# A change to a kernel

A Trainium2 kernel in Tile. Each change is traced through the code before it is run; then its result is given, and at the end why.

## The inputs

From the reference program:

~~~python
D_MODEL = 1024
BATCH = 1
SEQ = 512
DEPTH = 2
GRID_W = 64
CTX_LEN = 256
HEAD_DIM = 64
D_A = D_MODEL // 2
D_B = D_MODEL // 4
D_C = D_MODEL // 4
D_MIX = D_A + D_B + D_C
H_A = D_A // HEAD_DIM
H_B = D_B // HEAD_DIM
H_C = D_C // HEAD_DIM
D_IN = 2 * D_A + 2 * D_B + D_C
CHUNK = 128
CONV_W = 4
CONV_LEFT = 2
RG_C = 8.0
D_FF = -(-(8 * D_MODEL) // (3 * 256)) * 256
N_MOD = 6
DEEPNORM_ALPHA = (2 * DEPTH) ** 0.25
DEEPNORM_BETA = (8 * DEPTH) ** -0.25
LN_EPS = 1e-6
POS_BASE = 10000.0
kernel_name = "hybrid_rglru_chunkmlp_fourier_dit"
_drawn_inputs = setup_inputs
def setup_inputs(seed: int = 0) -> dict:
    key = jax.random.key(seed)
    ks = jax.random.split(key, 26)
    f32 = jnp.float32
    def nrm(k, shape, s):
        return jax.random.normal(k, shape, f32) * s
    a0 = jax.random.uniform(ks[13], (DEPTH, 2, D_A), f32, 0.9, 0.999)
    return {
        "x": nrm(ks[0], (BATCH, SEQ, D_MODEL), 1.0),
        "c": nrm(ks[1], (BATCH, D_MODEL), 1.0),
        "ctx": nrm(ks[2], (BATCH, CTX_LEN, D_MODEL), 1.0),
        "c_ctx": nrm(ks[3], (D_MODEL,), 1.0),
        "w_mod": nrm(ks[4], (DEPTH, D_MODEL, N_MOD * D_MODEL), 0.5 * D_MODEL ** -0.5),
        "b_mod": nrm(ks[5], (DEPTH, N_MOD * D_MODEL), 0.02),
        "w_in": nrm(ks[6], (DEPTH, D_MODEL, D_IN), D_MODEL ** -0.5),
        "conv_w": nrm(ks[7], (DEPTH, CONV_W, D_A), CONV_W ** -0.5),
        "conv_b": nrm(ks[8], (DEPTH, D_A), 0.02),
        "lru_wa": nrm(ks[9], (DEPTH, 2, H_A, HEAD_DIM, HEAD_DIM), HEAD_DIM ** -0.5),
        "lru_ba": nrm(ks[10], (DEPTH, 2, D_A), 0.02),
        "lru_wx": nrm(ks[11], (DEPTH, 2, H_A, HEAD_DIM, HEAD_DIM), HEAD_DIM ** -0.5),
        "lru_bx": nrm(ks[12], (DEPTH, 2, D_A), 0.02),
        "lru_lam": jnp.log(a0) - jnp.log1p(-a0),
        "sg_ws": nrm(ks[14], (DEPTH, H_B, CHUNK, CHUNK), CHUNK ** -0.5),
        "sg_b": 1.0 + nrm(ks[15], (DEPTH, H_B, CHUNK), 0.02),
        "fourier_w": nrm(ks[16], (DEPTH, H_C, HEAD_DIM, HEAD_DIM), HEAD_DIM ** -0.5),
        "g_mix": 1.0 + nrm(ks[17], (DEPTH, D_MIX), 0.02),
        "w_out": nrm(ks[18], (DEPTH, D_MIX, D_MODEL), DEEPNORM_BETA * D_MIX ** -0.5),
        "ln1_g": 1.0 + nrm(ks[19], (DEPTH, D_MODEL), 0.02),
        "ln1_b": nrm(ks[20], (DEPTH, D_MODEL), 0.02),
        "w_up": nrm(ks[21], (DEPTH, D_MODEL, 2 * D_FF), D_MODEL ** -0.5),
        "w_down": nrm(ks[22], (DEPTH, D_FF, D_MODEL), DEEPNORM_BETA * D_FF ** -0.5),
        "ln2_g": 1.0 + nrm(ks[23], (DEPTH, D_MODEL), 0.02),
        "ln2_b": nrm(ks[24], (DEPTH, D_MODEL), 0.02),
    }
def setup_inputs(seed=0):
    import zlib
    import numpy as np
    out = dict(_drawn_inputs(seed))
    spreads = {}
    factors = {'ctx': 8.0,
     'c_ctx': 5.732,
     'b_mod': 4.161,
     'conv_b': 8.0,
     'lru_wa': 4.763,
     'lru_ba': 48.364,
     'lru_bx': 8.0,
     'sg_b': 57.838,
     'g_mix': 23.301}
    for name, (base, spread) in spreads.items():
        noise = np.random.default_rng([zlib.crc32(name.encode()), seed]).standard_normal(out[name].shape)
        drawn = base * np.exp(spread * noise) if base else spread * noise
        out[name] = __import__('jax').numpy.asarray(drawn.astype(out[name].dtype))
    for name, factor in factors.items():
        out[name] = (out[name] * factor).astype(out[name].dtype)
    return out
~~~

## The kernel

This version passes the check below. Parts that the changes do not touch are left out, as marked.

~~~python
import math
from contextlib import ExitStack
import numpy as np
import concourse.bass as bass
import concourse.tile as tile
from concourse import mybir
from concourse._compat import with_exitstack
F32 = mybir.dt.float32
F32R = mybir.dt.float32r
AF = mybir.ActivationFunctionType
ALU = mybir.AluOpType
AX = mybir.AxisListType
P = 128
D = 1024
SEQ = 512
CTX = 256
DEPTH = 2
KC = D // P
NC_T = CTX // P
NL_T = SEQ // P
NT = NC_T + NL_T
TOK = CTX + SEQ
D_A = 512
MA = D_A // P
D_IN = 1792
D_FF = 2816
NFF = D_FF // P
N_MOD = 6
GRID_W = 64
HEAD = 64
EPS = 1e-6
ALPHA = (2 * DEPTH) ** 0.25
EPS_X = EPS * ALPHA * ALPHA
ARENA = 51200
GRAN = 128
AGE = 30
LRU_LAG = 20
LOAD_AGE = 30
FF_GROUPS = ((0, 4), (4, 8), (8, 12), (12, 17), (17, 22))
OUT_ORDER = (0, 1, 2, 3, 4, 5, 6, 7)
MIX_MODS = ((4, 5, 6, 8, 7, 9), ())
BETWEEN = 2
START_RESERVE = 11000
MIX_RESERVE = (12000, 9000)
STEPS = ("feaekZeeppzssz6ssgpgpsssVvvsvUuuumgmcLccw7RmtgmmDm", "faeekeeZpsspszzcsppVcssvsvgULuDsugwgtg")
PARAMS_AT = 5
NEXT_AT = {6: 0, 7: 2, 9: 1, 10: 3, 12: 6, 13: 7, 15: 8, 16: 9, 18: 4, 19: 5}
class Heap:
    def __init__(self, n):
        self.n = n // GRAN
        self.used = [False] * self.n
        self.freed = [-1000.0] * self.n
        self.clock = 0.0
    def alloc(self, cols, must=True, age=AGE):
        need = -(-cols // GRAN)
        best = None
# ... lines 57 to 81 left out
    def free(self, slot, lag):
        s, need = slot[0] // GRAN, slot[1]
        for i in range(s, s + need):
            assert self.used[i]
            self.used[i] = False
            self.freed[i] = self.clock + lag
    def free_cols(self):
        return GRAN * (self.n - sum(self.used))
class Buf:
    def __init__(self, k, cols, must=True, age=AGE):
        self.k = k
        self.cols = cols
        self.slot = k.heap.alloc(cols, must, age)
    def ap(self, dt=F32):
        return self.k.placed(self.slot[0], self.cols, dt)
    @property
    def f(self):
        return self.ap()
    @property
    def r(self):
        return self.ap(F32R)
    def free(self, lag=0):
        self.k.heap.free(self.slot, lag)
        self.slot = None
class TensorEngine:
    def __init__(self, tc, heap):
        self.tc, self.heap, self.fixed, self.prev = tc, heap, False, None
    def _emit(self, f, *args, **kw):
        i = f(*args, **kw)
        if self.fixed and self.prev is not None:
            self.tc.add_manual_dep(
                i.ins, self.prev.ins.name, mybir.DependencyInfo(mybir.DependencyClass.NoSync, mybir.DependencyReason.DATA), reason="order of the products"
            )
        self.prev = i
        return i
    def matmul(self, out, lhsT, rhs, **kw):
        n = math.prod(rhs.shape[1:]) * (1 if rhs.dtype == F32R else 4) / 2400
        self.heap.clock += n / 4 if "tile_position" in kw else n
        return self._emit(self.tc.nc.tensor.matmul, out, lhsT, rhs, **kw)
    def transpose(self, *args, **kw):
        self.heap.clock += 0.1
        return self._emit(self.tc.nc.tensor.transpose, *args, **kw)
class Unit:
    def __init__(self, name, cols, load, scale=None, zero=False, raw=False):
        self.name, self.cols, self.load, self.scale, self.zero, self.raw = name, cols, load, scale, zero, raw
        self.low = self.high = None
        self.is_split = False
class Kernel:
    def __init__(self, ctx, tc, t):
        self.tc, self.nc, self.t = tc, tc.nc, t
        self.cp = ctx.enter_context(tc.tile_pool(name="consts", bufs=1))
        self.ps = ctx.enter_context(tc.tile_pool(name="psum", bufs=1, space=bass.MemoryType.PSUM))
        self.heap = Heap(ARENA)
        self.pe = TensorEngine(tc, self.heap)
        self.places = {}
        self.small_n = 0
    def placed(self, col, cols, dt):
        key = (col, cols, dt)
        if key not in self.places:
            name = f"{'f' if dt == F32 else 'r'}_{col}_{cols}"
            self.places[key] = self.nc.alloc_sbuf_tensor_at(name, [P, cols], dt, offset=self.t["arena"] + 4 * col)
        return self.places[key][:, :]
    def buf(self, cols):
        return Buf(self, cols)
    def psum_big(self):
        return self.ps.tile([P, 1024], F32, tag="mm", name="mm", bufs=3)
    def psum_aux(self):
        return self.ps.tile([P, 512], F32, tag="aux", name="aux", bufs=2)
    def small(self, cols):
        n = self.small_n % 24
        self.small_n += 1
        return self.smalls[:, n * 24 : n * 24 + cols]
    def mm(self, out, lh, rh, first, last):
        nc = self.nc
        (lH, lL), (rH, rL) = lh, rh
        self.pe.matmul(out, lH, rH, start=first, stop=False)
        self.pe.matmul(out, lH, rL, start=False, stop=False)
        self.pe.matmul(out, lL, rH, start=False, stop=last)
    def tt(self, eng, out, a, b, op):
        return eng.tensor_tensor(out=out, in0=a, in1=b, op=op)
    def split(self, h, low, src, eng="act", sub=None):
        if eng == "act":
            i = self.nc.scalar.activation(h, src, AF.Copy)
        else:
            i = self.nc.vector.tensor_copy(h, src)
        self.tt(sub or self.nc.vector, low, src, h.bitcast(F32), ALU.subtract)
        return i
    def behind(self, insts, firsts):
        for i in insts:
            for f in firsts:
                self.tc.add_manual_dep(
                    i.ins, f.ins.name, mybir.DependencyInfo(mybir.DependencyClass.NoSync, mybir.DependencyReason.DATA), reason="activation tables"
                )
    def in_turn(self, insts):
        self.behind(insts, self.turn)
        self.turn = insts
    def rstd(self, out, var, scale, eps):
        n = var.shape[-1]
        v = self.small(n)
        self.nc.vector.tensor_scalar(out=v, in0=var, scalar1=scale, scalar2=eps, op0=ALU.mult, op1=ALU.add)
        self.nc.gpsimd.tensor_tensor(out=out, in0=v, in1=self.neghalf[:, 0:n], op=ALU.pow)
    def pump(self, reserve):
        while self.next_load < len(self.units):
            u = self.units[self.next_load]
            if self.next_load - self.next_use >= self.depth:
                break
            owed = sum(v.cols for v in self.units[self.next_use : self.next_load] if not (v.raw or v.is_split))
            if self.heap.free_cols() < reserve + u.cols + self.owe * owed:
                break
            b = Buf(self, u.cols, must=False, age=LOAD_AGE) if u.cols else None
            if b is not None and b.slot is None:
                break
            self._load(u, b)
    def _load(self, u, b):
        u.low = b
        if u.zero:
            self.nc.gpsimd.memset(b.f, 0.0)
        u.load(b.f if b is not None else None)
        self.next_load += 1
    def _split(self, u, must=True):
        if u.is_split or u.raw or u.low is None:
            return
        b = Buf(self, u.cols, must)
        if b.slot is None:
            return
        u.is_split = True
        u.high = b
        if u.scale is None:
            self.split(u.high.r, u.low.r, u.low.f, self.weng, self.wsub)
        else:
            u.scale(u)
    def use(self, name):
        i = self.next_use
        u = self.units[i]
        assert u.name == name, (u.name, name)
        while self.next_load <= i:
            v = self.units[self.next_load]
            self._load(v, Buf(self, v.cols) if v.cols else None)
        self._split(u)
        self.next_use += 1
        for j in range(i + 1, min(i + 1 + self.ahead, self.next_load)):
            v = self.units[j]
            if self.heap.free_cols() >= v.cols + self.reserve:
                self._split(v, False)
        self.pump(self.reserve)
        return u
    def use_all(self, names):
        return [self.use(n) for n in names]
    def drop(self, u):
        u.low.free()
        if u.high is not None:
            u.high.free()
    def consts(self):
        nc, t, cp = self.nc, self.t, self.cp
        self.cst = cp.tile([P, 3 * P], F32, tag="cst", name="cst")
# ... lines 237 to 239 left out
        self.neghalf = cp.tile([P, 8], F32, tag="neghalf", name="neghalf")
        nc.vector.memset(self.neghalf, -0.5)
        self.ones = cp.tile([P, P], F32, tag="ones", name="ones")
        nc.vector.memset(self.ones, 1.0)
        self.smalls = cp.tile([P, 24 * 24], F32, tag="smalls", name="smalls")
        self.sel = cp.tile([P, 2, P], F32R, tag="sel", name="sel")
        self.onesr = cp.tile([P, P], F32R, tag="onesr", name="onesr")
        self.Xb = [self.buf(D) for _ in range(NT)]
        self.X = [b.f for b in self.Xb]
        self.XTb = [[self.buf(n * D) for n in (NC_T, NL_T)] for _ in range(2)]
        self.XTv = [[b.r.rearrange("p (t k n) -> p t k n", k=KC, n=P) for b in bs] for bs in self.XTb]
        self.stc = cp.tile([P, KC, 32], F32, tag="stc", name="stc")
        self.modT = cp.tile([P, 4, KC, 2], F32, tag="modT", name="modT")
        self.par = cp.tile([P, P], F32, tag="par", name="par")
        self.spl = cp.tile([P, 2, 8], F32, tag="spl", name="spl")
    def XT(self, a, b):
        s, o = (0, 0) if b <= NC_T else (1, NC_T)
        assert a >= o
        return tuple(v[s][:, a - o : b - o] for v in self.XTv)
    def lhs_tok(self, t_i, k):
        return tuple(x[:, 0, k, :] for x in self.XT(t_i, t_i + 1))
    def rhs_tok(self, a, b, k):
        return tuple(x[:, :, k, :] for x in self.XT(a, b))
# ... lines 263 to 276 left out
    def selectors(self):
        nc, t = self.nc, self.t
        sl = self.buf(2 * P)
        nc.sync.dma_start(out=sl.f, in_=t["k_sel"])
        nc.vector.tensor_copy(self.sel.rearrange("p s n -> p (s n)"), sl.f)
        nc.vector.tensor_copy(self.onesr, self.ones)
        sl.free()
    def load_tokens(self):
        nc, t = self.nc, self.t
        for i in range(NC_T):
            nc.sync.dma_start(out=self.X[i], in_=t["ctx"][0, i * P : (i + 1) * P, :])
        nc.gpsimd.dma_start(out=self.posr.f[0:8, :], in_=t["k_posr"])
        nc.gpsimd.dma_start(out=self.pos.f[:, 0:512], in_=t["k_posc"])
        for i in range(NL_T):
            nc.sync.dma_start(out=self.X[NC_T + i], in_=t["x"][0, i * P : (i + 1) * P, :])
    def first_tokens(self):
        nc = self.nc
        self.rawb = self.buf(NT * D)
        self.raw = self.rawb.f.rearrange("p (k t n) -> p k t n", k=KC, n=P)
        st = []
# ... lines 297 to 317 left out
        return part
    def first_cols(self, ti, st):
        nc = self.nc
        if ti % 2 == 0:
            n = self.normal(self.X[ti], st)
        else:
            n = self.buf(D)
            nc.vector.tensor_scalar(out=n.f, in0=self.X[ti], scalar1=st[0], scalar2=st[1], op0=ALU.subtract, op1=ALU.mult)
        ps = self.psum_big()
        for k in range(KC):
            self.pe.transpose(ps[:, k * P : (k + 1) * P], n.f[:, k * P : (k + 1) * P], self.ident)
        nc.scalar.activation(self.raw[:, :, ti, :], ps.rearrange("p (k n) -> p k n", n=P), AF.Copy)
        n.free()
    def first_mod(self, ks):
        nc = self.nc
        for k in ks:
            for s, a, b in ((1, 0, NC_T), (0, NC_T, NT)):
                y = self.raw[:, k, a:b, :]
                nc.vector.tensor_scalar(
                    out=y, in0=y, scalar1=self.modT[:, 1, k, s : s + 1], scalar2=self.modT[:, 0, k, s : s + 1], op0=ALU.mult, op1=ALU.add
                )
                H, L = (x[:, :, k, :] for x in self.XT(a, b))
                nc.scalar.activation(H, y, AF.Copy)
                self.tt(nc.vector if s == 0 else nc.gpsimd, L, y, H.bitcast(F32), ALU.subtract)
    def first_proj(self, u, ps, ks):
        w = tuple(b.r.rearrange("p (k n) -> p k n", n=P) for b in (u.high, u.low))
        for k in ks:
            for a, b in ((0, NC_T), (NC_T, NT)):
                self.mm(ps[:, 256 + a * P : 256 + b * P], tuple(x[:, k, :] for x in w), self.rhs_tok(a, b, k), k == 0, k == KC - 1)
    def head(self, part):
        ka, kb = range(0, KC // 2), range(KC // 2, KC)
        parts = [part, self.mod_part(0, 2)]
# ... lines 350 to 353 left out
        us, ps = [], []
        def first(m):
            us.append(self.use(f"in0.a{m}"))
            ps.append(self.psum_big())
            self.first_proj(us[m], ps[m], ka)
        first(0)
        parts = [self.mod_part(0, 1)]
# ... lines 361 to 372 left out
    def params(self, l):
        self.params_cols(l)
        self.softplus()
    def params_cols(self, l):
        nc = self.nc
        u = self.use(f"par{l}")
        rows = u.low.f
        ps = self.psum_aux()
        self.pe.transpose(ps[:, 0:104], rows[0:104, :], self.ident[0:104, 0:104])
        nc.vector.tensor_copy(self.par[:, 0:104], ps[:, 0:104])
        self.drop(u)
# ... lines 384 to 389 left out
        nc.scalar.activation(s, a, AF.Sigmoid, scale=-1.0)
# ... lines 391 to 401 left out
    def mlp_mods(self, l):
        at = {1: [(l, 10)], 2: [(l, 11)]}
        if l == 0:
            at.update({f: [(1, blk)] for f, blk in NEXT_AT.items()})
        halves = {}
        for f, mods in at.items():
            for m, blk in mods:
                for i in range(2):
                    halves.setdefault(f + i, []).append((m, blk, i))
        return halves
# ... lines 412 to 414 left out
        us = self.use_all([f"mod{l}.{blk}.{q}" for q in range(4)])
# ... lines 416 to 424 left out
    def mod_part(self, l, blk):
        ps = self.mod_block(l, blk)
        b = self.buf(512)
        self.nc.scalar.activation(b.f, ps, AF.Copy)
        return b
# ... lines 430 to 457 left out
    def mod_streams(self, m, blk):
        return 2 if m == 0 or blk < 4 else 1
# ... lines 460 to 500 left out
    def bcast_row(self, out, src):
        self.nc.sync.dma_start(out=out, in_=src.partition_broadcast(P))
    def gate_rows(self, l, j, ctx_too):
        bs = [self.buf(D) for _ in range(2 if ctx_too else 1)]
        for b in bs:
            self.bcast_row(b.f, self.t["b_mod"][l][j * D : (j + 1) * D])
        return bs, [b.f for b in bs]
    def ln_stats(self, x, eps, scale=None):
        nc = self.nc
        st = self.small(12).rearrange("p (c s) -> p c s", s=6)
        for c in range(2):
            nc.vector.bn_stats(out=st[:, c, :], in_=x[:, c * 512 : (c + 1) * 512])
        return self.ln_end(st, eps, scale)
    def ln_end(self, st, eps, scale=None):
        nc = self.nc
        mv = self.small(4)
        nc.vector.bn_aggr(out=mv[:, 0:2], in_=st)
        self.rstd(mv[:, 2:3], mv[:, 1:2], 1.0, eps)
        r = mv[:, 2:3]
        if scale is not None and scale != 1.0:
            nc.vector.tensor_scalar(out=mv[:, 3:4], in0=r, scalar1=scale, scalar2=None, op0=ALU.mult)
            r = mv[:, 3:4]
        return mv[:, 0:1], r
    def normal(self, x, stats=None):
        nc = self.nc
        mu, r = stats or self.ln_stats(x, EPS_X)
        n = self.buf(D)
        nm = self.small(4)[:, 0:1]
        nc.vector.scalar_tensor_tensor(out=nm, in0=mu, scalar=-1.0, in1=r, op0=ALU.mult, op1=ALU.mult)
        nc.scalar.activation(n.f, x, AF.Identity, bias=nm, scale=r)
        return n
    def modulate(self, ti, n, slot, eng):
        nc = self.nc
        s = 1 if ti < NC_T else 0
        for g in range(2):
# ... lines 536 to 547 left out
            H, L = (x[:, 0].rearrange("p k n -> p (k n)")[:, c] for x in self.XT(ti, ti + 1))
# ... lines 549 to 551 left out
        n.free()
    def post_ln(self, ti, st, g, b, last):
        nc = self.nc
        x = self.X[ti]
        mu, r = self.ln_end(st, EPS, None if last else ALPHA)
        for c in (slice(0, 512), slice(512, 1024)) if last else (slice(0, 1024),):
            n = self.buf(D)
            nc.vector.scalar_tensor_tensor(out=n.f[:, c], in0=x[:, c], scalar=mu, in1=g[:, c], op0=ALU.subtract, op1=ALU.mult)
            nc.vector.scalar_tensor_tensor(out=x[:, c], in0=n.f[:, c], scalar=r, in1=b[:, c], op0=ALU.mult, op1=ALU.add)
            n.free()
            if last:
                nc.sync.dma_start(out=self.t["out"][0, (ti - NC_T) * P : (ti - NC_T + 1) * P, c], in_=x[:, c])
    def ends(self, tiles, project, m, rows, slot, fill, cuts, done):
# ... lines 565 to 568 left out
        def run(n):
            for _ in range(min(n, len(fill))):
                fill.pop(0)()
        def mod(i):
            if 0 <= i and not last:
                ti = tiles[i]
                self.modulate(ti, ns.pop(ti), slot, nc.vector if i > len(tiles) - 3 else nc.gpsimd)
# ... lines 576 to 593 left out
        run(len(fill))
    def parts(self, names, chunks, early):
        us, ps = self.use_all(names[:early]), []
        def piece(j, i):
            if j == len(us):
                us.append(self.use(names[j]))
            if i == 0:
                ps.append(self.psum_big())
            a, b = chunks[i]
            w = tuple(x.r.rearrange("p (k n) -> p k n", n=P) for x in (us[j].high, us[j].low))
            for k in range(KC):
                self.mm(ps[j][:, 256 + a * P : 256 + b * P], tuple(x[:, k, :] for x in w), self.rhs_tok(a, b, k), k == 0, k == KC - 1)
            if i == len(chunks) - 1:
                self.drop(us[j])
        order = [(j, i) for i in range(len(chunks)) for j in range(early)]
        n = len(order) - early
        order = order[:n] + [(j, i) for i in range(len(chunks) - 1) for j in range(early, len(names))] + order[n:]
        order += [(j, len(chunks) - 1) for j in range(early, len(names))]
        return [lambda j=j, i=i: piece(j, i) for j, i in order], ps
    def ln_rows(self, l, which, last):
        bs = [self.buf(D), self.buf(D)]
        g, bb = (b.f for b in bs)
        self.bcast_row(g, self.t[f"ln{which}_g"][l])
        self.bcast_row(bb, self.t[f"ln{which}_b"][l])
        if not last:
            self.nc.gpsimd.tensor_scalar(out=bb, in0=bb, scalar1=ALPHA, scalar2=0.0, op0=ALU.mult, op1=ALU.add)
        return bs, g, bb
    def chan_proj(self, u, lo):
        ps = self.psum_big()
        w = tuple(b.r.rearrange("p (k n) -> p k n", n=P) for b in (u.high, u.low))
        for a, b in ((0, NC_T), (NC_T, NT)):
            if a * P >= lo:
                o = ps[:, 256 + a * P : 256 + b * P]
                for k in range(KC):
                    self.mm(o, tuple(x[:, k, :] for x in w), self.rhs_tok(a, b, k), k == 0, k == KC - 1)
        return ps
    def conv(self, m, ps):
        nc, par = self.nc, self.par
        w = lambda k: par[:, 48 + k * 4 + m : 49 + k * 4 + m]
        xc = self.buf(TOK)
        nc.scalar.activation(xc.f, ps[:, 256:1024], AF.Identity, bias=par[:, 64 + m : 65 + m], scale=w(2))
        for k in (0, 1, 3):
            for a, b in ((0, 256), (256, 768)):
                o0, o1 = a + max(0, 2 - k), b - max(0, k - 2)
                i0 = 256 + o0 + k - 2
                o = xc.f[:, o0:o1]
                nc.vector.scalar_tensor_tensor(out=o, in0=ps[:, i0 : i0 + o1 - o0], scalar=w(k), in1=o, op0=ALU.mult, op1=ALU.add)
        return [xc]
    def conv_split(self, cv):
        xh, xl = self.buf(TOK), self.buf(TOK)
        self.split(xh.r, xl.r, cv[0].f)
        cv += [xh, xl]
# ... lines 646 to 707 left out
    def rms(self, y):
        nc = self.nc
        j = self.buf(256)
        ss = self.small(4)
        nc.scalar.activation(j.f, y, AF.Square, accum_out=ss[:, 0:1])
        j.free()
        self.rstd(ss[:, 1:2], ss[:, 0:1], 1.0 / 256, EPS)
        nc.vector.tensor_scalar(out=y, in0=y, scalar1=ss[:, 1:2], scalar2=None, op0=ALU.mult)
    def put_group(self, y, ti, k):
        n = y.shape[-1] // P
        ps = self.psum_aux()
        for q in range(n):
            self.pe.transpose(ps[:, q * P : (q + 1) * P], y[:, q * P : (q + 1) * P], self.ident)
        H, L = (x[:, :, k : k + 2, :] for x in self.XT(ti, ti + n // 2))
        src = ps[:, 0 : n * P].rearrange("p (t k n) -> p t k n", k=2, n=P)
        self.nc.scalar.activation(H, src, AF.Copy)
        self.nc.vector.tensor_tensor(out=L, in0=src, in1=H.bitcast(F32), op=ALU.subtract)
    def split_psum(self, h, low, src):
        self.nc.scalar.activation(h, src, AF.Copy)
        self.nc.vector.tensor_tensor(out=low, in0=src, in1=h.bitcast(F32), op=ALU.subtract)
    def fourier_maps(self, l):
        u = self.use(f"fw{l}")
        wf = u.low.f
        bd = [self.buf(512), self.buf(512)]
        ps = self.psum_aux()
        for k in range(2):
            for c, mat in enumerate((self.c64, self.s64)):
                self.pe.matmul(ps[:, k * 256 + c * P : k * 256 + (c + 1) * P], mat, wf[:, k * P : (k + 1) * P], start=True, stop=True)
        self.split_psum(bd[0].r, bd[1].r, ps)
        self.drop(u)
        return bd
    def gating_maps(self, l):
        u = self.use(f"sg{l}")
        ws = [self.buf(512), self.buf(512)]
        ps = self.psum_aux()
        for h in range(4):
            self.pe.transpose(ps[:, h * P : (h + 1) * P], u.low.f[:, h * P : (h + 1) * P], self.ident)
        self.split_psum(ws[0].r, ws[1].r, ps)
        self.drop(u)
        return ws
    def fourier_in(self, u, lo):
        pz = self.chan_proj(u, lo)
        self.drop(u)
        zt = (self.buf(TOK), self.buf(TOK))
        self.split_psum(zt[0].r[:, lo:], zt[1].r[:, lo:], pz[:, 256 + lo : 1024])
        return zt
    def fourier_cols(self, tiles, bd, zt):
        bdv = tuple(b.r.rearrange("p (k n) -> p k n", n=256) for b in bd)
        zc = [(self.buf(512), self.buf(512)) for _ in tiles]
        for n, ti in enumerate(tiles):
            ps = self.psum_aux()
            o = ps.rearrange("p (c k e) -> p k c e", c=2, k=2)
            for k in range(2):
                self.mm(o[:, k], tuple(b.r[:, ti * P : (ti + 1) * P] for b in zt[k]), tuple(x[:, k, :].rearrange("p (c e) -> p c e", c=2) for x in bdv), True, True)
            self.split_psum(*(b.r for b in zc[n]), ps)
        return zc
    def fourier(self, l, tiles, zc, between):
        ctx_too = tiles[0] == 0
        zcv = [tuple(b.r.rearrange("p (c n) -> p c n", c=2) for b in pair) for pair in zc]
        late = []
        def positions(mat, base, cnt):
            for m in range(cnt):
                if base + m == BETWEEN:
                    between()
                ps = self.psum_aux()
                for c in range(2):
                    for j in range(cnt):
                        self.mm(
                            ps[:, 0:256], mat(c, j, m), tuple(x[:, c, :] for x in zcv[base + j]),
                            c == 0 and j == 0, c == 1 and j == cnt - 1,
                        )
                y = self.buf(256)
                self.nc.scalar.activation(y.f, ps[:, 0:256], AF.Copy)
                self.rms(y.f)
                late.append((y, tiles[base + m]))
                if len(late) > 1:
                    put()
            for pair in zc[base : base + cnt]:
                for b in pair:
                    b.free()
        def put():
            y, ti = late.pop(0)
            self.put_group(y.f, ti, 6)
            y.free()
        if ctx_too:
            uc = self.use("dftc")
            positions(lambda c, j, m: tuple(b.r[:, c * 512 + j * 256 + m * P : c * 512 + j * 256 + (m + 1) * P] for b in (uc.high, uc.low)), 0, NC_T)
            self.drop(uc)
        us = self.use_all([f"{nm}{l}.{q}" for nm in ("k_cosl", "k_sinl") for q in range(2)])
        def mat(c, j, m):
            u = us[2 * c + j // 2]
            o = (j % 2) * 512 + m * P
            return (u.high.r[:, o : o + P], u.low.r[:, o : o + P])
        positions(mat, NC_T if ctx_too else 0, NL_T)
        for u in us:
            self.drop(u)
        return put
    def gelu(self, out, ps, then=None):
        nc = self.nc
        def rest(src):
            self.behind([nc.scalar.activation(out, src, AF.Gelu)], self.turn)
            if then is not None:
                then()
        if self.hold:
            nc.scalar.activation(out, ps, AF.Copy)
            self.late.append(lambda: rest(out))
        else:
            rest(ps)
    def gating_in(self, tiles, half, pair, w, then=None):
        z = self.buf(512)
        ps = self.psum_aux()
        for n in range(2):
            for k in range(KC):
                o = ps[:, n * 256 : (n + 1) * 256]
                self.mm(o, self.lhs_tok(tiles[2 * pair + n], k), tuple(x[:, k % 4, :] for x in w[k // 4]), k == 0, k == KC - 1)
        self.gelu(z.f, ps, (lambda: then(z)) if then is not None else None)
        return z
    def gating_norm(self, pair, z, vb):
        nc = self.nc
        st, mv, rs = [self.small(24), self.small(24)], self.small(16), self.small(8)
        heads = [z.f[:, n * 256 + h * 64 : n * 256 + h * 64 + 64] for n in range(2) for h in range(4)]
        for i, v in enumerate(heads):
            nc.vector.bn_stats(out=st[i // 4][:, (i % 4) * 6 : (i % 4) * 6 + 6], in_=v)
        for i, v in enumerate(heads):
            nc.vector.bn_aggr(out=mv[:, i * 2 : i * 2 + 2], in_=st[i // 4][:, (i % 4) * 6 : (i % 4) * 6 + 6])
        self.rstd(rs, mv.rearrange("p (h s) -> p h s", s=2)[:, :, 1], 1.0, EPS)
        for i, v in enumerate(heads):
            nc.vector.tensor_scalar(out=v, in0=v, scalar1=mv[:, 2 * i : 2 * i + 1], scalar2=rs[:, i : i + 1], op0=ALU.subtract, op1=ALU.mult)
        src = z.f.rearrange("p (n h c) -> p h n c", n=2, c=64)
        H, L = (b.r.rearrange("p (h n c) -> p h n c", h=4, c=64)[:, :, 2 * pair : 2 * pair + 2, :] for b in vb)
        for h in range(4):
            self.split(H[:, h], L[:, h], src[:, h])
        z.free()
    def gating(self, tiles, ub, vb, ws):
        nc, par = self.nc, self.par
        n_t = len(tiles)
        for h in range(4):
            ps = self.psum_aux()
            lh = tuple(b.r[:, h * P : (h + 1) * P] for b in ws)
            o = ps[:, 0 : n_t * 64]
            self.mm(o, lh, tuple(b.r[:, h * n_t * 64 : (h + 1) * n_t * 64] for b in vb), True, True)
            for q, b in enumerate(ub):
                g = b.f.rearrange("p (n c) -> p n c", c=256)[:, :, h * 64 : (h + 1) * 64]
                src = o[:, q * 128 : (q + 1) * 128].rearrange("p (t c) -> p t c", c=64)
                nc.vector.scalar_tensor_tensor(out=g, in0=src, scalar=par[:, 100 + h : 101 + h], in1=g, op0=ALU.add, op1=ALU.mult)
        for b in vb + ws:
            b.free()
        for n in range(n_t):
            self.rms(ub[n // 2].f[:, n % 2 * 256 : n % 2 * 256 + 256])
    def mixing(self, l, first, gate_rows):
        nc, t = self.nc, self.t
        last = l == DEPTH - 1
        tiles = list(range(NC_T, NT)) if last else list(range(NT))
        lo = 256 if last else 0
        n0, n_t = tiles[0], len(tiles)
        self.reserve, self.owe, self.ahead, self.weng = MIX_RESERVE[l], 1, 2, "act"
        self.wsub = nc.gpsimd
        self.pe.fixed = True
        cv = []
        for m, ps in enumerate(first):
            cv.append(self.conv(m, ps))
            self.conv_split(cv[m])
        hs = {}
        parts, mods = {}, list(MIX_MODS[l])
        def mod(n=1):
            for blk in [b for b in parts if b not in (4, 5)]:
                self.mod_put(l, blk, parts.pop(blk))
            for _ in range(min(n, len(mods))):
                blk = mods.pop(0)
                parts[blk] = self.mod_part(l, blk)
        self.gw, gt, work, bd = [], [], [], []
        self.turn, self.late, self.hold = [], [], True
# ... lines 880 to 882 left out
        vb = []
        held = {"z": [], "v": [], "u": []}
        sq = []
# ... lines 886 to 891 left out
            def rest():
                y = hs[m]
                nc.vector.tensor_tensor(out=y.f[:, lo:], in0=y.f[:, lo:], in1=g.f[:, lo:], op=ALU.mult)
                nc.scalar.activation(g.f[:, lo:], y.f[:, lo:], AF.Square)
                if m > 0:
                    self.tt(nc.gpsimd if m < MA - 1 else nc.vector, sq[0].f[:, lo:], sq[0].f[:, lo:], g.f[:, lo:], ALU.add)
                    g.free()
# ... lines 899 to 982 left out
        def group_a():
# ... lines 984 to 987 left out
            for m in range(MA):
                y = hs[m]
                nc.vector.tensor_tensor(out=y.f[:, lo:], in0=pr[:, 256 + lo : 1024], in1=y.f[:, lo:], op=ALU.mult)
                for a, b in ((0, NC_T), (NC_T, NT)):
                    if a >= n0:
                        H, L = (x[:, :, m, :] for x in self.XT(a, b))
# ... lines 994 to 1003 left out
        def project(ti, hf, o):
            c = slice(hf * 512, (hf + 1) * 512)
            for k in OUT_ORDER:
                self.mm(o, self.lhs_tok(ti, k), (wo[k].high.r[:, c], wo[k].low.r[:, c]), k == OUT_ORDER[0], k == OUT_ORDER[-1])
        def done():
            for u in wo.values():
                self.drop(u)
# ... lines 1011 to 1015 left out
    def chunks(self, lo):
        return [(a, a + 2) for a in range(lo // P, NT, 2)]
    def residual(self, ti, c, ps, m, eng):
        tb = self.buf(c.stop - c.start)
        self.nc.vector.tensor_tensor(out=tb.f, in0=ps[:, c], in1=m[:, c], op=ALU.mult)
        self.tt(eng, self.X[ti][:, c], self.X[ti][:, c], tb.f, ALU.add)
        tb.free()
# ... lines 1023 to 1037 left out
    def mlp(self, l, first):
        nc = self.nc
        last = l == DEPTH - 1
        tiles = list(range(NC_T, NT)) if last else list(range(NT))
        lo = 256 if last else 0
        self.reserve, self.owe, self.ahead, self.weng = 6000, 1, 3, "act"
        groups, parts, rows, ready = FF_GROUPS, {}, None, []
# ... lines 1045 to 1047 left out
        for gi, (f0, f1) in enumerate(groups):
# ... lines 1049 to 1071 left out
            if final:
                lnb, lg, lb = self.ln_rows(l, 2, last)
            ws = [[self.use(f"dn{l}.{gi}.{hf}.{q}") for q in range((f1 - f0 + 1) // 2)] for hf in range(2)]
            wv = [[tuple(b.r.rearrange("p (k n) -> p k n", n=512) for b in (u.high, u.low)) for u in us] for us in ws]
            def project(ti, hf, o):
                c = ti * P - lo
                for f in range(f0, f1):
                    self.mm(o, tuple(b.r[:, c : c + P] for b in hq[f]), tuple(q[:, (f - f0) % 2, :] for q in wv[hf][(f - f0) // 2]), f == f0, f == f1 - 1)
            def done():
                for u in ws[0] + ws[1]:
                    self.drop(u)
                for f in range(f0, f1):
                    for b in hq.pop(f):
                        b.free()
            if final:
                fill, ps = self.parts([f"in{l + 1}.a{m}" for m in range(3)], self.chunks(0), 2) if not last else ([], None)
                self.ends(tiles, project, m5, (lg, lb), None if last else 0, fill, (2, 2), done)
                if not last:
                    for b in self.Xb[:NC_T]:
                        b.free()
            else:
                for ti in tiles:
                    ps = self.psum_big()
                    for hf in range(2):
                        project(ti, hf, ps[:, hf * 512 : (hf + 1) * 512])
                    self.residual(ti, slice(0, D), ps, m5[1 if ti < NC_T else 0], nc.gpsimd)
                done()
        for b in m5b + lnb:
            b.free()
        return ps, rows
    def plan(self):
        nc, t = self.nc, self.t
        us = []
        def dma(src, pat, **kw):
            return lambda b: nc.sync.dma_start(out=b.rearrange(pat, **kw), in_=src)
        def mod(l, blk, qs=range(4)):
            for q in qs:
                src = t["w_mod"][l][q * 256 : (q + 1) * 256, blk * 512 : (blk + 1) * 512].rearrange("(k p) n -> p k n", p=P)
                us.append(Unit(f"mod{l}.{blk}.{q}", 1024, dma(src, "p (k n) -> p k n", n=512), raw=True))
        def cols(name, l, c0):
            src = t["w_in"][l][:, c0 : c0 + P].rearrange("(k p) n -> p k n", p=P)
            us.append(Unit(name, 1024, dma(src, "p (k n) -> p k n", n=P)))
        def gates(l, m):
            def load(b):
                v = b.rearrange("p (m x d e) -> p m x d e", m=2, x=2, d=2)
                for x, nm in enumerate(("lru_wa", "lru_wx")):
                    for d in range(2):
                        for par in range(2):
                            src = t[nm][l][d].rearrange("(m two) c e -> two c m e", two=2)[par, :, m : m + 2, :]
                            nc.sync.dma_start(out=v[par * 64 : par * 64 + 64, :, x, d, par * 64 : par * 64 + 64], in_=src)
            us.append(Unit(f"gw{l}.{m}", 1024, load, zero=True))
        def maps(l):
            def load(b):
                for par in range(2):
                    nc.sync.dma_start(
                        out=b[par * 64 : par * 64 + 64, :].rearrange("p (k n) -> p k n", n=P)[:, :, par * 64 : par * 64 + 64],
                        in_=t["fourier_w"][l].rearrange("(k two) c e -> two c k e", two=2)[par],
                    )
            us.append(Unit(f"fw{l}", 256, load, zero=True, raw=True))
        def spatial(l):
            us.append(Unit(f"sg{l}", 512, dma(t["sg_ws"][l].rearrange("h p q -> p h q"), "p (h q) -> p h q", q=P), raw=True))
        def wout(l, k):
            src = t["w_out"][l][k * P : (k + 1) * P, :]
            def scale(u):
                g = self.par[:, 92 + k : 93 + k]
                nc.scalar.activation(u.high.r, u.low.f, AF.Copy, scale=g)
                nc.vector.scalar_tensor_tensor(out=u.low.r, in0=u.low.f, scalar=g, in1=u.high.r.bitcast(F32), op0=ALU.mult, op1=ALU.subtract)
            us.append(Unit(f"out{l}.{k}", 1024, dma(src, "p n -> p n"), scale=scale))
        def up(l, f):
            for g in range(2):
                src = t["w_up"][l][:, g * D_FF + f * P : g * D_FF + (f + 1) * P].rearrange("(k p) n -> p k n", p=P)
                us.append(Unit(f"up{l}.{f}.{g}", 1024, dma(src, "p (k n) -> p k n", n=P)))
        def down(l, gi, f0, f1):
            for hf in range(2):
                for q in range((f1 - f0 + 1) // 2):
                    r0 = (f0 + 2 * q) * P
                    r1 = min(r0 + 256, f1 * P)
                    src = t["w_down"][l][r0:r1, hf * 512 : (hf + 1) * 512].rearrange("(k p) n -> p k n", p=P)
                    us.append(Unit(f"dn{l}.{gi}.{hf}.{q}", 4 * (r1 - r0), dma(src, "p (k n) -> p k n", n=512)))
        def dft(l):
            for nm in ("k_cosl", "k_sinl"):
                for q in range(2):
                    us.append(Unit(f"{nm}{l}.{q}", 1024, dma(t[nm][:, q * 1024 : (q + 1) * 1024], "p n -> p n")))
        def params(l):
            def load(b):
                def put(r0, n, src):
                    nc.sync.dma_start(out=b[r0 : r0 + n, :], in_=src)
                put(0, 48, t["b_mod"][l].rearrange("(r p) -> r p", p=P))
                put(48, 16, t["conv_w"][l].rearrange("k (m p) -> (k m) p", p=P))
                put(64, 4, t["conv_b"][l].rearrange("(m p) -> m p", p=P))
                put(68, 8, t["lru_ba"][l].rearrange("d (m p) -> (d m) p", p=P))
                put(76, 8, t["lru_bx"][l].rearrange("d (m p) -> (d m) p", p=P))
                put(84, 8, t["lru_lam"][l].rearrange("d (m p) -> (d m) p", p=P))
                put(92, 8, t["g_mix"][l].rearrange("(m p) -> m p", p=P))
                put(100, 4, t["sg_b"][l])
            us.append(Unit(f"par{l}", P, load, raw=True))
        for l in range(DEPTH):
            if l == 0:
# ... lines 1170 to 1181 left out
            for x in STEPS[l]:
# ... lines 1183 to 1197 left out
                    mod(l, mods.pop(0))
                elif x == "w":
                    spatial(l)
                elif x in "UV":
                    for q in range(2):
                        c0 = 1280 if x == "V" else 1024
                        src = t["w_in"][l][q * 512 : (q + 1) * 512, c0 : c0 + 256].rearrange("(k p) n -> p k n", p=P)
                        us.append(Unit(f"in{l}.{x.lower()}{q}", 1024, dma(src, "p (k n) -> p k n", n=256)))
            if l == 0:
                us.append(Unit("dftc", 1024, dma(t["k_dftc"], "p n -> p n")))
            dft(l)
            for k in OUT_ORDER:
                wout(l, k)
            nxt = 0
            for gi, (f0, f1) in enumerate(FF_GROUPS):
                while nxt < min(f1 + 1, NFF):
                    up(l, nxt)
                    if l == 0 and nxt == PARAMS_AT:
                        params(1)
# ... lines 1217 to 1226 left out
    def run(self):
# ... lines 1228 to 1233 left out
        self.pump(self.reserve)
        self.pe.fixed = True
        ps = self.head(self.first_tokens())
        self.depth = 12
# ... lines 1238 to 1243 left out
def backbone_kernel(ctx: ExitStack, tc: tile.TileContext, t: dict):
    Kernel(ctx, tc, t).run()
def shape_constants():
    i = np.arange(P)
    ident = np.eye(P)
    def dft(n):
        a = 2.0 * np.pi * (np.outer(np.arange(n), np.arange(n)) % n) / n
        return np.cos(a), np.sin(a)
    c64, s64 = dft(HEAD)
    k_small = np.concatenate([ident, np.kron(np.eye(2), c64) / 8.0, np.kron(np.eye(2), s64) / 8.0], 1)
    def tiles(a):
        return a.reshape(-1, P, a.shape[1]).transpose(1, 0, 2).reshape(P, -1)
    cl, sl = dft(SEQ)
    cc, sc = dft(CTX)
    k_dftc = np.concatenate([tiles(cc), -tiles(sc)], 1) / np.sqrt(CTX)
    quarter = D // 4
    freqs = np.power(np.float32(10000.0), -np.arange(quarter, dtype=np.float32) / np.float32(quarter)).astype(np.float32)
    def enc(p):
        ang = (p.astype(np.float32)[:, None] * freqs[None, :]).astype(np.float64)
        return np.concatenate([np.sin(ang), np.cos(ang)], -1)
    onehot = np.zeros((8, NL_T, P))
    for t in range(NL_T):
        onehot[2 * t + i // GRID_W, t, i] = 1.0
    sel = np.stack([(i % 32 == s)[:, None] * np.ones((1, P)) for s in range(2)], 1)
    out = {
        "k_small": k_small,
        "k_sel": sel.reshape(P, 2 * P),
        "k_posc": ALPHA * enc(i % GRID_W),
        "k_posr": np.concatenate([ALPHA * enc(np.arange(8)), onehot.reshape(8, NL_T * P)], 1),
        "k_cosl": tiles(cl) / np.sqrt(SEQ),
        "k_sinl": -tiles(sl) / np.sqrt(SEQ),
        "k_dftc": k_dftc,
    }
    return {k: np.ascontiguousarray(v, dtype=np.float32) for k, v in out.items()}
_INS = [
    "x", "c", "ctx", "c_ctx", "w_mod", "b_mod", "w_in", "conv_w", "conv_b", "lru_wa", "lru_ba", "lru_wx", "lru_bx", "lru_lam",
    "sg_ws", "sg_b", "fourier_w", "g_mix", "w_out", "ln1_g", "ln1_b", "w_up", "w_down", "ln2_g", "ln2_b",
]
_OUT = ((1, SEQ, D), "float32")
def kernel(**inputs):
    import concourse.bacc as _bacc
    from concourse.bass_utils import run_bass_kernel_spmd as _run
    nc = _bacc.Bacc("TRN2", target_bir_lowering=False, num_devices=1)
    arrays, t = {}, {}
    named = [(n, np.ascontiguousarray(inputs[n])) for n in _INS] + list(shape_constants().items())
    for name, a in named:
        arrays[f"in_{name}_dram"] = a
        t[name] = nc.dram_tensor(f"in_{name}_dram", a.shape, mybir.dt.from_np(a.dtype), kind="ExternalInput").ap()
    t["out"] = nc.dram_tensor("out_0_dram", _OUT[0], mybir.dt.float32, kind="ExternalOutput").ap()
    nc.alloc_sbuf_tensor("arena", [P, ARENA], F32)
# ... lines 1294 to 1299 left out
~~~

## The check

Each version is built for the chip and then run in the instruction-level simulator with its race detector on. The run must end, and the outputs must be finite and agree with the reference within bounds. A version can fail by a data race, a semaphore race, a deadlock, NaN or inf, wrong values, a read of memory that it has not written, or a refusal by the build. The simulator fills memory that was never written with NaN and refuses most reads of bytes that still belong to an earlier tile. Tile gives a tile its slot at its first write; tiles of one tag take their slots in the order in which the code first writes them, while other ready work may be reordered; a deadlock over slots is found when the kernel is built.

## Change 1, to the kernel above

~~~diff
--- before.py
+++ after.py
@@ -789,15 +789,16 @@
             y, ti = late.pop(0)
             self.put_group(y.f, ti, 6)
             y.free()
+        def halves(u):
+            return u.low.r[:, 0:512], u.low.r[:, 512:1024]
         if ctx_too:
-            uc = self.use("dftc")
-            positions(lambda c, j, m: tuple(b.r[:, c * 512 + j * 256 + m * P : c * 512 + j * 256 + (m + 1) * P] for b in (uc.high, uc.low)), 0, NC_T)
-            self.drop(uc)
-        us = self.use_all([f"{nm}{l}.{q}" for nm in ("k_cosl", "k_sinl") for q in range(2)])
+            uc = self.use_all(["dftc0", "dftc1"])
+            positions(lambda c, j, m: tuple(b[:, j * 256 + m * P : j * 256 + (m + 1) * P] for b in halves(uc[c])), 0, NC_T)
+            for u in uc:
+                self.drop(u)
+        us = self.use_all([f"{nm}{l}.{q}" for nm in ("k_cosl", "k_sinl") for q in range(NL_T)])
         def mat(c, j, m):
-            u = us[2 * c + j // 2]
-            o = (j % 2) * 512 + m * P
-            return (u.high.r[:, o : o + P], u.low.r[:, o : o + P])
+            return tuple(b[:, m * P : (m + 1) * P] for b in halves(us[4 * c + j]))
         positions(mat, NC_T if ctx_too else 0, NL_T)
         for u in us:
             self.drop(u)
@@ -824,19 +825,21 @@
         return z
     def gating_norm(self, pair, z, vb):
         nc = self.nc
-        st, mv, rs = [self.small(24), self.small(24)], self.small(16), self.small(8)
-        heads = [z.f[:, n * 256 + h * 64 : n * 256 + h * 64 + 64] for n in range(2) for h in range(4)]
-        for i, v in enumerate(heads):
-            nc.vector.bn_stats(out=st[i // 4][:, (i % 4) * 6 : (i % 4) * 6 + 6], in_=v)
-        for i, v in enumerate(heads):
-            nc.vector.bn_aggr(out=mv[:, i * 2 : i * 2 + 2], in_=st[i // 4][:, (i % 4) * 6 : (i % 4) * 6 + 6])
-        self.rstd(rs, mv.rearrange("p (h s) -> p h s", s=2)[:, :, 1], 1.0, EPS)
-        for i, v in enumerate(heads):
-            nc.vector.tensor_scalar(out=v, in0=v, scalar1=mv[:, 2 * i : 2 * i + 1], scalar2=rs[:, i : i + 1], op0=ALU.subtract, op1=ALU.mult)
+        su, sq, rs = self.small(8), self.small(8), self.small(8)
+        zv = z.f.rearrange("p (g c) -> p g c", c=64)
+        def wide(x):
+            return x.unsqueeze(2).to_broadcast([P, 8, 64])
+        nc.vector.tensor_reduce(out=su, in_=zv, axis=AX.X, op=ALU.add)
+        nc.vector.scalar_tensor_tensor(out=zv, in0=wide(su), scalar=-1.0 / 64, in1=zv, op0=ALU.mult, op1=ALU.add)
         src = z.f.rearrange("p (n h c) -> p h n c", n=2, c=64)
-        H, L = (b.r.rearrange("p (h n c) -> p h n c", h=4, c=64)[:, :, 2 * pair : 2 * pair + 2, :] for b in vb)
-        for h in range(4):
-            self.split(H[:, h], L[:, h], src[:, h])
+        here = (slice(None), slice(None), slice(2 * pair, 2 * pair + 2))
+        j = vb[1].f.rearrange("p (h n c) -> p h n c", h=4, c=64)[here]
+        nc.scalar.activation(j, src, AF.Square)
+        nc.vector.tensor_reduce(out=sq.rearrange("p (n h) -> p h n", n=2), in_=j, axis=AX.X, op=ALU.add)
+        self.rstd(rs, sq, 1.0 / 64, EPS)
+        nc.vector.tensor_tensor(out=zv, in0=zv, in1=wide(rs), op=ALU.mult)
+        H, L = (b.r.rearrange("p (h n c) -> p h n c", h=4, c=64)[here] for b in vb)
+        self.split(H, L, src)
         z.free()
     def gating(self, tiles, ub, vb, ws):
         nc, par = self.nc, self.par
@@ -1150,8 +1153,8 @@
                     us.append(Unit(f"dn{l}.{gi}.{hf}.{q}", 4 * (r1 - r0), dma(src, "p (k n) -> p k n", n=512)))
         def dft(l):
             for nm in ("k_cosl", "k_sinl"):
-                for q in range(2):
-                    us.append(Unit(f"{nm}{l}.{q}", 1024, dma(t[nm][:, q * 1024 : (q + 1) * 1024], "p n -> p n")))
+                for q in range(NL_T):
+                    us.append(Unit(f"{nm}{l}.{q}", 1024, dma(t[nm][:, q * 1024 : (q + 1) * 1024], "p n -> p n"), raw=True))
         def params(l):
             def load(b):
                 def put(r0, n, src):
@@ -1204,7 +1207,8 @@
                         src = t["w_in"][l][q * 512 : (q + 1) * 512, c0 : c0 + 256].rearrange("(k p) n -> p k n", p=P)
                         us.append(Unit(f"in{l}.{x.lower()}{q}", 1024, dma(src, "p (k n) -> p k n", n=256)))
             if l == 0:
-                us.append(Unit("dftc", 1024, dma(t["k_dftc"], "p n -> p n")))
+                for q in range(2):
+                    us.append(Unit(f"dftc{q}", 1024, dma(t["k_dftc"][:, q * 1024 : (q + 1) * 1024], "p n -> p n"), raw=True))
             dft(l)
             for k in OUT_ORDER:
                 wout(l, k)
@@ -1256,6 +1260,12 @@
     cl, sl = dft(SEQ)
     cc, sc = dft(CTX)
     k_dftc = np.concatenate([tiles(cc), -tiles(sc)], 1) / np.sqrt(CTX)
+    def parts(a):
+        a = np.ascontiguousarray(a, dtype=np.float32)
+        u = a.view(np.uint32)
+        high = ((u + 0x7FF + ((u >> 12) & 1)) & np.uint32(0xFFFFF000)).view(np.float32)
+        both = np.stack([high, a - high], 1).reshape(P, 2, -1, 512)
+        return both.transpose(0, 2, 1, 3).reshape(P, -1)
     quarter = D // 4
     freqs = np.power(np.float32(10000.0), -np.arange(quarter, dtype=np.float32) / np.float32(quarter)).astype(np.float32)
     def enc(p):
@@ -1270,9 +1280,9 @@
         "k_sel": sel.reshape(P, 2 * P),
         "k_posc": ALPHA * enc(i % GRID_W),
         "k_posr": np.concatenate([ALPHA * enc(np.arange(8)), onehot.reshape(8, NL_T * P)], 1),
-        "k_cosl": tiles(cl) / np.sqrt(SEQ),
-        "k_sinl": -tiles(sl) / np.sqrt(SEQ),
-        "k_dftc": k_dftc,
+        "k_cosl": parts(tiles(cl) / np.sqrt(SEQ)),
+        "k_sinl": parts(-tiles(sl) / np.sqrt(SEQ)),
+        "k_dftc": parts(k_dftc),
     }
     return {k: np.ascontiguousarray(v, dtype=np.float32) for k, v in out.items()}
 _INS = [
~~~

### Trace

1. Hunks in order.
- `fourier`: adds `halves(u)`, two 512-column `.r` views of `u.low`; `dftc` becomes `dftc0`, `dftc1`; `us` grows from 4 units to 8; `mat` indexes `us[4 * c + j]`.
- `gating_norm`: `bn_stats`/`bn_aggr` give way to two `tensor_reduce`, a broadcast `scalar_tensor_tensor`, a `Square` into `vb[1].f`, and one `split` for four heads.
- `dft` in `plan`: four units per matrix, `raw=True`.
- `dftc` in `plan`: two units, `raw=True`.
- `shape_constants`: adds `parts`, a host split into high and low.
- The constants dictionary: `k_cosl`, `k_sinl`, `k_dftc` pass through `parts`.

2. Host layout. `tiles(cl)` is [128, 4·512] = [128, 2048]. `np.stack([high, a - high], 1)` is [128, 2, 2048], reshaped to [128, 2, 4, 512], transposed to [128, 4, 2, 512], flattened to [128, 4096]. Chunk q, columns q·1024 to (q+1)·1024, holds the high part of row tile q, then its low part. `k_dftc` [128, 1024] becomes [128, 2048]: chunk 0 cosine, chunk 1 negated sine. The rounding adds 0x7FF plus bit 12 and masks 12 bits; entries are at most 1/16 in size, so no carry overflows the exponent. The two parts sum to `a`.

3. Does `mat` pick the old block? Old: c=0, j=0, m=0 gives `us[0]`, offset 0, column 0 of `k_cosl`. New: `us[0]`, high 0:128, low 512:640. For c=0, j=3, m=1: old `us[1]`, offset 640, column 1664 = row tile 3, column 128; new `us[3]`, high 128:256. For c=1, j=3, m=3: old `us[3]`, offset 896, row tile 3 of `k_sinl`; new `us[7]` = `k_sinl{l}.3`, high 384:512, low 896:1024. Context: old column c·512 + j·256 + m·128; new `uc[c]`, j·256 + m·128, at most 384:512. All agree, in the (high, low) order that `mm` unpacks.

4. Unit names. `plan` appends `dftc0`, `dftc1`, then `k_cosl{l}.0` to `.3` and `k_sinl{l}.0` to `.3`; `use_all` asks in that order, so `assert u.name == name` holds. `drop` tests `u.high is not None`, which covers raw units.

5. Heap. Old: four units with `low` and `high`, 4·2·1024 = 8192 columns. New: 8·1024 = 8192, and `dftc` stays at 2048. The peak of these units is unchanged. `alloc` is partly left out, so the shifted placement cannot be followed.

6. Who writes the bytes under the name the matmul reads? `placed` keys on `(col, cols, dt)`: `.f` is the tensor `f_{col}_1024` of F32, `.r` is the separate tensor `r_{col}_1024` of F32R at the same offset. Before the change, `_split` ran `self.split(u.high.r, u.low.r, u.low.f, ...)`: ScalarE wrote `u.high.r` and `tt` wrote `u.low.r`, so each F32R matmul operand had an engine writer under its own name. Now `_split` returns at `if u.is_split or u.raw`. The only writer is `u.load(b.f ...)`, a `nc.sync.dma_start` with an F32 destination. The reader is `self.pe.matmul(out, lH, rH, ...)` with `lH = u.low.r[:, 0:128]` of `dftc0`. No instruction writes `r_{col}_1024` for this unit before that read.

7. Is that an ordering gap? The code mixes the names elsewhere: `_split` writes `u.low.r` over bytes that the DMA wrote as `.f`, and the heap hands freed columns to tensors of other names, so the passing version needs overlap handled by address. This makes a missing wait between DMA and matmul unlikely, but it does not settle the matter, since a DMA write under `.f` followed by a TensorE read under `.r` is a new pairing in the printed code. A race or a stale read stays possible.

8. Is the operand legal as produced? The Trainium skill, "DMA: Bandwidth & Descriptors", states that a float32r destination always counts as a cast and that a cast needs the GpSimd queue. So float32r is a format that data is converted into, and this `nc.sync` DMA does not convert. The kernel treats it so: `selectors` loads `k_sel` into `sl.f` and then runs `nc.vector.tensor_copy(self.sel..., sl.f)`, although its values 0 and 1 are exact. The printed raw units `fw`, `sg` and `par` are read through `u.low.f`. The high halves already have 12 low bits clear; the low halves `a - high` have at most about 12 significant bits, so the values would survive. Whether the build refuses an F32R matmul input whose last writer is F32, the Trainium skill does not say. What is certain from the lines: 2 + 8 units per first layer feed F32R matmuls with no F32R writer, on every schedule.

9. `gating_norm` values. `zv` is [128, 8, 64] with g = n·4 + h. `su` sums 64 channels; `wide(su)·(-1/64) + zv` centres in place. `src` is [p, h, n, c], strides 64, 256, 1. `j` is [128, 4, 2, 64]; for six tiles h steps 384, pair 0 covers columns 0:128 of each head, pair 2 covers 256:384; for four tiles h steps 256, pair 1 covers 128:256. The reduce writes `sq` viewed [p, h, n] to index n·4 + h, which is the g of `wide(rs)`. `rstd` uses `neghalf[:, 0:8]`, 8 wide, and scale 1/64 gives the variance. The arithmetic matches.

10. Operands. All are in SBUF from partition 0, so no two VectorE inputs start in different quadrants. `src`, `j`, `H`, `L` carry three free dims; n and c merge in `j`, `H`, `L` but not in `src`. The Trainium skill, "SBUF — State Buffer", describes operands as step and count pairs in a 4-D layout; per-instruction limits it does not give, so the single `split` carries a small build risk. `wide` adds a zero step to a read only.

11. The scratch `j`. ScalarE writes `vb[1].f`, VectorE reads it, and VectorE's `tt` in `split` overwrites the same bytes as `L` under `.r`. Read and overwrite sit on one FIFO queue with the `wide(rs)` multiply between them, and that multiply depends on `sq`. `gating` reads `vb[1].r`, whose last writer is `L`, F32R. The buffer now also has an F32 writer, a milder form of step 8. By the Trainium skill, "ScalarE: Activation LUTs", a load precedes every activation that needs one, so `Square` beside held `Gelu` costs time at most.

12. `small` ring. `gating_norm` took four slots and now takes three, plus one in `rstd`, of 24. Later slots shift; each use is shorter-lived than a full turn in the printed lines, and no manual dependency went with the removed block.

13. Weighing. Indices, names, space and norm arithmetic close. The open fault is step 6 and step 8: matmuls read DMA-written F32 bytes as F32R with the converting write removed. It holds on every schedule and would be met at the build, ahead of the possible race or stale read of step 7. The pre-rounded values mean that a build which accepts the operand would probably give right results, so a pass is a real second outcome. The forecast is a refusal by the build.

Verdict before the run: the build refuses it (chance of passing: 40 in 100).

### Result

The version read memory that it had not written, or went out of bounds.

~~~text
RuntimeError: Attempt to read data for sbuf tensor r_30080_1024_453 (id: 65) accessed memory that's potentially conflicting with
  - f_30080_1024_148 (line 142, id: 49)
~~~

## Why change 1 failed

Another version passed the same check. Against the failing version:

~~~diff
--- before.py
+++ after.py
@@ -122,8 +122,9 @@
         self.heap.clock += 0.1
         return self._emit(self.tc.nc.tensor.transpose, *args, **kw)
 class Unit:
-    def __init__(self, name, cols, load, scale=None, zero=False, raw=False):
+    def __init__(self, name, cols, load, scale=None, zero=False, raw=False, rounded=False):
         self.name, self.cols, self.load, self.scale, self.zero, self.raw = name, cols, load, scale, zero, raw
+        self.rounded = rounded
         self.low = self.high = None
         self.is_split = False
 class Kernel:
@@ -196,7 +197,7 @@
         u.low = b
         if u.zero:
             self.nc.gpsimd.memset(b.f, 0.0)
-        u.load(b.f if b is not None else None)
+        u.load(b.r if u.rounded else b.f if b is not None else None)
         self.next_load += 1
     def _split(self, u, must=True):
         if u.is_split or u.raw or u.low is None:
@@ -1107,6 +1108,8 @@
         us = []
         def dma(src, pat, **kw):
             return lambda b: nc.sync.dma_start(out=b.rearrange(pat, **kw), in_=src)
+        def pool(src):
+            return lambda b: nc.gpsimd.dma_start(out=b, in_=src)
         def mod(l, blk, qs=range(4)):
             for q in qs:
                 src = t["w_mod"][l][q * 256 : (q + 1) * 256, blk * 512 : (blk + 1) * 512].rearrange("(k p) n -> p k n", p=P)
@@ -1154,7 +1157,7 @@
         def dft(l):
             for nm in ("k_cosl", "k_sinl"):
                 for q in range(NL_T):
-                    us.append(Unit(f"{nm}{l}.{q}", 1024, dma(t[nm][:, q * 1024 : (q + 1) * 1024], "p n -> p n"), raw=True))
+                    us.append(Unit(f"{nm}{l}.{q}", 1024, pool(t[nm][:, q * 1024 : (q + 1) * 1024]), raw=True, rounded=True))
         def params(l):
             def load(b):
                 def put(r0, n, src):
@@ -1208,7 +1211,7 @@
                         us.append(Unit(f"in{l}.{x.lower()}{q}", 1024, dma(src, "p (k n) -> p k n", n=256)))
             if l == 0:
                 for q in range(2):
-                    us.append(Unit(f"dftc{q}", 1024, dma(t["k_dftc"][:, q * 1024 : (q + 1) * 1024], "p n -> p n"), raw=True))
+                    us.append(Unit(f"dftc{q}", 1024, pool(t["k_dftc"][:, q * 1024 : (q + 1) * 1024]), raw=True, rounded=True))
             dft(l)
             for k in OUT_ORDER:
                 wout(l, k)
~~~

The message reports a read of `r_30080_1024_453` on bytes that belong to `f_30080_1024_148`. `placed` keys on `(col, cols, dt)`, so `.f` and `.r` of one `Buf` are two tensors at one offset. Change 1 made the DFT units `raw=True`: `_load` fills them by `u.load(b.f ...)`, `_split` returns at `u.raw`, and `halves` hands `u.low.r` to the matmul. The last writer used the F32 name, the reader the F32R name. The message names no unit; `dftc0`, the first such read, is likely.

The deciding rule comes from the message and the check: for most reads, this matmul's among them, the last write of the bytes must be under the tensor that reads them. In the passing kernel the same `u.load(b.f ...)` was protected by `self.split(u.high.r, u.low.r, u.low.f, ...)`, which rewrote the bytes under `.r`.

The repair adds `rounded`, loads through `b.r if u.rounded`, and sets it on all DFT units. `pool` issues from `nc.gpsimd` because the Trainium skill, "DMA: Bandwidth & Descriptors", counts a float32r destination as a cast, which only GpSimd's queue does. The operand gains a converting writer under its own name, which cures the reported fault. Harm on a chip is unsettled (not run): the bytes were loaded, but how TensorE treats unconverted F32 read as F32R is open.

The trace in hindsight. Step 6 found the cause: "No instruction writes `r_{col}_1024` for this unit before that read." Step 7 then tested only ordering and left it at "A race or a stale read stays possible." It never applied the check's stated refusal of bytes that belong to another tile, although `placed` shows two tensors on one offset, on every schedule.

Step 13 went wrong: "would be met at the build" assumed a build check that step 8 had left open. The version built. Its claim that, with an accepting build, a pass is "a real second outcome" weighed values only and ignored ownership.

The counts of steps 2, 3, 5, 9 and 12 hold on recount. Step 11's second suspicion, `j` written through `vb[1].f`, likely remains in the passing version, since the repair's hunks do not touch `gating_norm`; `split` rewrites those bytes as `L` under `.r` before `gating` reads them. Step 10's build risk did not arise.

To carry over. When a change removes the instruction that rewrote a buffer, and `.f` and `.r` are separate tensors placed at one offset, check that the last write of the bytes uses the tensor that the reader names. A mismatch meets the simulator's ownership check, which outranks a guessed build refusal.
